# A change to a kernel

A Trainium2 kernel in raw Bass. Each change is traced through the code before it is run; then its result is given, and at the end why.

## The inputs

From the reference program:

~~~python
D_MODEL = 1024
BATCH = 1
SEQ = 128
DEPTH = 2
DEC_BATCH = 1
DEC_SEQ = 256
PAST_LEN = 128
GRID_W = 64
N_EVEN = (DEPTH + 1) // 2
N_ODD = DEPTH // 2
EPS = 1e-6
GLA_HEADS = 4
GLA_DK = 64
GLA_DV = 128
GLA_LOWRANK = 16
GLA_GATE_TEMP = 16.0
GLA_CHUNK = 64
ATT_HEADS = 8
ATT_KV_HEADS = 2
ATT_GROUP = ATT_HEADS // ATT_KV_HEADS
ATT_HD = 64
WINDOW = 128
ATT_BLOCK = 128
ROPE_BASE = 10000.0
ROPE_AXIS_DIMS = ATT_HD // 2
NEG = -1e30
IN_WIDTHS = (GLA_HEADS * GLA_DK, GLA_HEADS * GLA_DK, GLA_HEADS * GLA_DV, GLA_HEADS * GLA_DV,
             ATT_HEADS * ATT_HD, ATT_KV_HEADS * ATT_HD, ATT_KV_HEADS * ATT_HD, 2 * GLA_LOWRANK)
IN_WIDTH = sum(IN_WIDTHS)
IN_SPLITS = tuple(int(v) for v in np.cumsum(IN_WIDTHS)[:-1])
MIX_WIDTH = GLA_HEADS * GLA_DV + ATT_HEADS * ATT_HD
RWKV_HEAD = 64
RWKV_HEADS = D_MODEL // RWKV_HEAD
W_LORA = 64
A_LORA = 64
G_LORA = 128
RWKV_LN_EPS = 64e-5
N_GROUPS = 4
EXP_PER_GROUP = 4
N_EXPERTS = N_GROUPS * EXP_PER_GROUP
TOP_K = 2
~~~

The reference program's inputs, by name, type and shape:

~~~text
x_prompt: float32 [1, 128, 1024]
x_sample: float32 [1, 256, 1024]
c: float32 [1, 1024]
cache_attn_k: float32 [1, 1, 128, 2, 64]
cache_attn_v: float32 [1, 1, 128, 2, 64]
state_gla: float32 [1, 1, 2, 4, 64, 128]
state_rwkv: float32 [1, 1, 2, 16, 64, 64]
c_ctx: float32 [1024]
ada_w: float32 [2, 1024, 6144]
ada_b: float32 [2, 6144]
norm_mix: float32 [2, 1024]
norm_ffn: float32 [2, 1024]
norm_out: float32 [1024]
ev_w_in: float32 [1, 1024, 2336]
ev_w_out: float32 [1, 1024, 1024]
gla_dec_w: float32 [1, 2, 16, 256]
gla_dec_b: float32 [1, 2, 256]
gla_norm: float32 [1, 128]
att_sink: float32 [1, 8]
rw_mu: float32 [1, 6, 1024]
rw_wr: float32 [1, 1024, 1024]
rw_wk: float32 [1, 1024, 1024]
rw_wv: float32 [1, 1024, 1024]
rw_wo: float32 [1, 1024, 1024]
rw_w0: float32 [1, 2, 1024]
rw_w1: float32 [1, 2, 1024, 64]
rw_w2: float32 [1, 2, 64, 1024]
rw_a0: float32 [1, 2, 1024]
rw_a1: float32 [1, 2, 1024, 64]
rw_a2: float32 [1, 2, 64, 1024]
rw_g1: float32 [1, 1024, 128]
rw_g2: float32 [1, 128, 1024]
rw_kk: float32 [1, 1024]
rw_ka: float32 [1, 1024]
rw_rk: float32 [1, 16, 64]
rw_lnx_w: float32 [1, 1024]
rw_lnx_b: float32 [1, 1024]
moe_w_grp: float32 [2, 1024, 4]
moe_b_grp: float32 [2, 4]
moe_w_exp: float32 [2, 1024, 16]
moe_b_exp: float32 [2, 16]
moe_w_gate: float32 [2, 16, 1024, 512]
moe_w_up: float32 [2, 16, 1024, 512]
moe_w_down: float32 [2, 16, 512, 1024]
~~~

## The kernel

This version passes the check below. Parts that the changes do not touch are left out, as marked.

~~~python
from contextlib import ExitStack
import numpy as np
import concourse.bass as bass
from concourse import mybir
F32 = mybir.dt.float32
I32 = mybir.dt.int32
U32 = mybir.dt.uint32
ALU = mybir.AluOpType
ACT = mybir.ActivationFunctionType
AX = mybir.AxisListType.X
P = 128
D = 1024
KC = D // P
CTX, LAT = 128, 256
T = CTX + LAT
STREAMS = ((0, 0, CTX), (1, CTX, T))
TILE = 2048
RING = 6
MC = 6 * KC
HD = 64
CH = 64
NCH = T // CH
GH, GV = 4, 128
AH, AKV = 8, 2
LR = 16
# ... lines 26 to 31 stand in the diff
LN_EPS = 64e-5
HALF_DECAY = float(np.exp(-0.5))
N_ADA = 2 * MC // 2
QUAD = 4
# ... lines 36 to 60 left out
V_DECB = V_GNORM + 1
V_N = V_DECB + 4
LEVELS = (1, 2, 4, 8, 16, 32)
C_ID = 0
C_ONES = C_ID + P
# ... lines 66 to 78 left out
C_TINY = C_PERM + HD
C_EPS = C_TINY + 1
C_KEEP4 = C_EPS + 1
C_N = C_KEEP4 + 12
def constants():
# ... lines 84 to 117 left out
    row = (t // 64).astype(np.float32)[None, :] * freqs[:, None]
# ... lines 119 to 124 left out
    for half in (0, 32):
# ... lines 126 to 138 left out
        self.eng, self.sem, self.past, self.n, self.at = eng, sem, past, 0, 0
# ... lines 140 to 142 left out
    def inc(self, ins):
        ins.then_inc(self.sem, 1)
        self.n += 1
# ... lines 146 to 151 left out
        self.at = i * per
# ... lines 153 to 155 left out
        self.at = 0
def build(nc, xT, cst, rcst, vec, sinkr, ckT, cv, zgla, zrwkv, wrt, brt, dec2, wa2, wstream,
          yT, kT_out, vT_out, gla_out, rwkv_out):
    ctx = ExitStack()
    def sb(name, words):
        return ctx.enter_context(nc.sbuf_tensor(name, [P, words], F32))
    def sem(name):
        return ctx.enter_context(nc.semaphore(name))
    def lent(name):
        return nc.alloc_semaphore(name=name)
    with ctx:
        ring = sb("ring", RING * TILE)
        XT_ = sb("XT", KC * T)
        HT_ = sb("HT", KC * T)
        C = sb("consts", C_N)
        V = sb("vecs", V_N)
# ... lines 172 to 174 left out
        A = sb("arena", ARENA)
        ps = ctx.enter_context(nc.psum_tensor("ps", [P, 8 * 512], F32))
        XT = XT_[:, :].rearrange("p (k t) -> p k t", k=KC)
        HT = HT_[:, :].rearrange("p (k t) -> p k t", k=KC)
        mod = MOD[:, :].rearrange("p (l a k c) -> p l a k c", l=2, a=6, k=KC)
        gain = GAIN[:, :].rearrange("p (l w k c) -> p l w k c", l=2, w=2, k=KC)
        ident = C[:, C_ID:C_ID + P]
        ones = C[:, C_ONES:C_ONES + P]
        heads = C[:, C_HEADS:C_HEADS + P]
        def bank(b, cols=T, at=0):
            return ps[:, b * 512 + at:b * 512 + at + cols]
        def area(at, words, **dims):
            v = A[:, at:at + words]
            if not dims:
                return v
            names = " ".join(dims)
            return v.rearrange(f"p ({names}) -> p {names}", **dims)
        w_in = [sem(f"weight_tile_in_slot{i}") for i in range(RING)]
        w_used = sem("weight_tiles_used")
# ... lines 194 to 216 left out
        def tile_in(pe, n, i=0):
            pe.wait_ge(w_in[n % RING], i * 16 + 16 * (n // RING + 1))
        def tile(n, **dims):
            names = " ".join(dims)
            return ring[:, n % RING * TILE:(n % RING + 1) * TILE].rearrange(f"p ({names}) -> p {names}", **dims)
        def linear(pe, at, chunks, rhs, ready, freed, rhs_wait=None, last_of=2, first=0):
# ... lines 223 to 240 left out
        dve_o, act_o = Order(nc.vector, s_dve), Order(nc.scalar, s_act)
# ... lines 242 to 283 left out
        s_sq, s_ss, s_var, s_sd, s_rs, s_xn = (sem("squares_ready"), sem("square_sums_ready"), sem("variance_ready"),
                                               sem("std_ready"), sem("rstd_ready"), sem("normalised_ready"))
# ... lines 286 to 288 left out
        with nc.Block() as block:
# ... lines 290 to 293 left out
            def _(act):
# ... lines 295 to 311 left out
                for k in range(KC):
                    act.wait_ge(s_xn, k + 1)
                    for c, a, b in STREAMS:
                        act_o.inc(act.activation(HT[:, k, a:b], HT[:, k, a:b], ACT.Identity,
                                                 bias=mod[:, 0, 0, k, c:c + 1], scale=gain[:, 0, 0, k, c:c + 1]))
# ... lines 317 to 499 left out
        S = area(at_tmp, 3 * T, b=3, t=T)
# ... lines 501 to 538 left out
                def mix(u):
                    h, b = units[u]
                    kv = h // (AH // AKV)
                    pe.wait_ge(s_ptc, u + 1)
                    if u >= 2:
                        pe.wait_ge(s_aoc, u - 1)
                    vs = [VR[:, 0, HD * kv:HD * kv + HD]] if b < 0 else \
                        [CV[:, kv, :], VR[:, 1, HD * kv:HD * kv + HD], VR[:, 2, HD * kv:HD * kv + HD]]
                    o = bank(5 + u % 2, P)[HD * (h % 2):HD * (h % 2) + HD]
                    for a, v in enumerate(vs):
                        mm = pe.matmul(o, v, PTR[:, u % 2, P * a:P * a + P], start=a == 0, stop=a == len(vs) - 1)
                    mm.then_inc(s_ao, 1)
# ... lines 551 to 655 left out
        with nc.Block() as block:
# ... lines 657 to 683 left out
            def _(dve):
# ... lines 685 to 718 left out
                for s in range(3):
                    if s == 0:
                        ada_dve(dve, gla_quads[1], 4 + gla_quads[1] % 2)
                    more = len(lanes_at(s + 1))
# ... lines 723 to 745 left out
            def _(act):
# ... lines 747 to 761 left out
                for s in range(4):
                    if s < 3:
                        more = len(lanes_at(s + 1))
# ... lines 765 to 846 left out
        with nc.Block() as block:
# ... lines 848 to 851 left out
            def _(dve):
                of = [OF[:, d].rearrange("p h t -> p (h t)") for d in range(2)]
                sg, ot = SG.rearrange("p h t -> p (h t)"), OT[:, 0:4].rearrange("p h t -> p (h t)")
                half = [slice(2 * T * x, 2 * T * x + 2 * T) for x in range(2)]
# ... lines 856 to 866 left out
            def _(act):
# ... lines 868 to 872 left out
                for x in range(2):
                    half = SQ4[:, 2 * T * x:2 * T * x + 2 * T]
# ... lines 875 to 897 left out
        SQ, SQS, RSD = area(14443, KC * T, k=KC, t=T), area(0, T), area(T, T)
        RSN = area(ARENA - T, T)
        mixer0_sems = [s_kg, s_placed, s_kdr, s_dk, s_in, s_in_ev, s_side, s_rows, s_ldp, s_rope, s_free, s_z, s_l, s_zv, s_tot, s_b, s_e, s_qk, s_am, s_ams, s_zin, s_go, s_gz, s_goc, s_gzc, s_go2, s_gsq, s_gss, s_gv, s_gsd]
        def out_block(l, at, src, end, name, done=()):
# ... lines 902 to 939 left out
        def moe_block(l, at, end, squares):
# ... lines 941 to 947 left out
            RW = area(r0 + 240, 3 * 64, a=3, e=64)
# ... lines 949 to 955 left out
            OFFI = A[:, r0 + 549:r0 + 549 + NE].bitcast(I32)
# ... lines 957 to 966 left out
            (s_rw, s_lg, s_m, s_ex, s_mk, s_rk, s_gu, s_silu, s_hid, s_dn, s_acc, s_ord, s_nss, s_nrs, s_nxn, s_nma, s_nmd,
             s_lt, s_ltt, s_ht, s_hr, s_sl, s_sct, s_cnt, s_pf, s_tp, s_tf, s_wr) = router_sems = tuple(lent(tag + n) for n in (
# ... lines 969 to 976 left out
            TOK = area(b0, KC * (SLOTS + CAP), k=KC, s=SLOTS + CAP)
            o1 = b0 + KC * (SLOTS + CAP)
            ROWE = area(o1, 2 * D, b=2, d=D)
            o2 = o1 + 2 * D
            o3 = o2 + 3 * D
            YR = area(o3, 6 * D, x=2, a=3, d=D)
# ... lines 983 to 989 stand in the diff
            ROWAT = area(o5 + 18, 6, x=2, a=3)
            G12I = A[:, o5 + 24:o5 + 30].bitcast(U32)
            SELL = area(o5 + 30, 6 * CAP, y=2, a=3, s=CAP)
            GH = area(o5 + 30 + 6 * CAP, 2 * T, y=2, t=T)
            ZROW = area(o5 + 30 + 6 * CAP + 2 * T, D)
            o6 = o5 + 30 + 6 * CAP + 2 * T + D
# ... lines 996 to 1003 stand in the diff
                "last_selections_stored", "mixed_rows_turned", "mixed_rows_added", "last_products_ready",
                "state_chunks_ready"))
            norm = norms[0]
            norms[0] += 1
            GB = area(b0, NE * T, e=NE, t=T)
# ... lines 1009 to 1016 stand in the diff
                    "sorted_rows_in3", "sorted_rows_in4", "sorted_rows_in5"))
            rows = nc.dram_tensor(tag + "rows", (SLOTS + CAP + 1, D), F32).ap()
            def route_sp(sp):
# ... lines 1020 to 1024 left out
            def route_pe(pe):
# ... lines 1026 to 1028 left out
                pe.matmul(bank(7), ones, SQ[:, KC - 1, :], start=False, stop=True).then_inc(s_nss, 1)
# ... lines 1030 to 1053 left out
                pe.matmul(bank(0, 4 * NE), ones, CU.rearrange("p a e -> p (a e)"), start=False, stop=True).then_inc(s_rk, 1)
# ... lines 1055 to 1062 left out
            def route_act(act):
                act.wait_ge(s_nss, 1)
                act_o(act.activation(RSD, bank(7), ACT.Ln, bias=C[:, C_EPS:C_EPS + 1], scale=1.0 / D))
                act.activation(RSD, RSD, ACT.Exp, scale=-0.5).then_inc(s_nrs, 1)
                for k in range(KC):
                    if k in BY_DVE:
                        continue
                    act.wait_ge(s_nxn, k + 1)
                    for c, x0, x1 in STREAMS:
                        last = act.activation(HT[:, k, x0:x1], HT[:, k, x0:x1], ACT.Identity,
                                              bias=mod[:, l, 3, k, c:c + 1], scale=gain[:, l, 1, k, c:c + 1])
# ... lines 1074 to 1081 stand in the diff
                act.wait_ge(s_m, 1)
                for a in range(3):
                    act_o.inc(act.activation(RW[:, a, 44:48], LG[:, a, 0:4], ACT.Exp, bias=RW[:, a, 40:41],
                                             accum_out=RW[:, a, 48:49]))
                    act_o.inc(act.activation(RW[:, a, 49:50], RW[:, a, 38:39], ACT.Exp, bias=RW[:, a, 39:40]))
                act_o.wait()
# ... lines 1088 to 1094 stand in the diff
                dve_o.inc(dve.memset(CU[:, 0, :], 0.0))
                dve_o.inc(dve.memset(TOK[:, :, SLOTS:SLOTS + CAP], 0.0))
                dve.wait_ge(s_nrs, 1)
                for k in range(KC):
                    x = dve.tensor_tensor(HT[:, k, :], XT[:, k, :], RSD, ALU.mult)
# ... lines 1100 to 1162 left out
                dve.tensor_copy(S12I, S12).then_inc(s_sl, 1)
                dve.wait_ge(s_ex, 1)
                x1, den = RW[:, :, 49:50], RW[:, :, 53:54]
# ... lines 1166 to 1172 left out
                dve_o(dve.tensor_tensor(by_group, gb, F1.unsqueeze(2).broadcast_to([P, 3, NG, EPG]), ALU.mult))
                dve.sem_inc(s_sl, 1)
            with nc.Block() as block:
                @block.sync
# ... lines 1177 to 1183 stand in the diff
                def gathered_pe(pe):
                    def turn_mixed(a):
                        pe.wait_ge(s_y, a + 1)
                        if a == 2:
                            pe.wait_ge(s_t0a, 1)
                        for k in range(KC):
                            mm = pe.transpose(mixed(a, k), YR[:, 0, a, P * k:P * k + P], ident)
                        mm.then_inc(s_t0, 1)
                    def turn_sorted():
                        pe.wait_ge(s_sell, 1)
                        for y in range(2):
                            for a in range(3):
                                mm = pe.transpose(bank(6 + y, P, P * a)[0:CAP], SELL[:, y, a, :], ident)
                        mm.then_inc(s_turn_l, 1)
                        for g in range(12):
                            b, half = divmod(g, 2)
                            if half == 0:
                                pe.wait_ge(s_rin[b], 16)
                            if g == 2:
                                pe.wait_ge(s_gh, 1)
                            if g >= 4:
                                pe.wait_ge((s_hg, s_hd)[half], b - 1)
                            for x in range(4):
# ... lines 1207 to 1263 stand in the diff
                                  stop=True).then_inc(s_fin, 1)
                def gathered_act(act):
                    act.wait_ge(s_sl, 1)
                    act.wait_ge(s_zr, 48)
                    act.sem_inc(s_rout, 32)
                    def sorted_stored():
                        act.wait_ge(s_turn_l, 1)
                        act.activation(GH[0:CAP], ps[0:CAP, 3072:4096].rearrange("p (y t) -> p y t", y=2)[:, :, 0:T],
                                       ACT.Copy).then_inc(s_gh, 1)
                        for b in range(6):
                            act.wait_ge(s_ga, 2 * b + 1)
# ... lines 1275 to 1310 stand in the diff
                    order(dve.tensor_scalar(rowat, s12, OFF[:, NE - 2:NE - 1], None, ALU.is_lt))
                    order(dve.scalar_tensor_tensor(out=rowat, in0=s12, scalar=-float(ZERO_AT), in1=rowat,
                                                   op0=ALU.add, op1=ALU.mult))
                    order(dve.tensor_scalar(rowat, rowat, float(ZERO_AT), None, ALU.add))
                    order.inc(dve.tensor_copy(G12I, rowat))
                    order(dve.tensor_scalar(G14.rearrange("p x a -> p (x a)"), s12, OFF[:, NE - 1:NE], None, ALU.is_lt))
# ... lines 1317 to 1319 left out
                    order.wait()
                    for y in range(2):
# ... lines 1322 to 1326 left out
                        order.wait()
                        order(dve.tensor_tensor(SELL[:, y], SELL[:, y], SEL2, ALU.add))
                    dve.sem_inc(s_sell, 1)
                    def sorted_stored():
                        for b in range(6):
                            dve.wait_ge(s_ga, 2 * b + 2)
                            dve.tensor_copy(TOK[:, 4:8, P * b:P * b + P],
                                            bank(TURN_BANKS[(2 * b + 1) % 4], 512).rearrange("p (k t) -> p k t", k=4)
                                            ).then_inc(s_hd, 1)
                    def mix(a):
                        dve.wait_ge(s_yin[a], 32 * l + 32)
                        order(dve.tensor_scalar(YR[:, 0, a, :], YR[:, 0, a, :], RW[:, a, 54:55], None, ALU.mult))
                        dve.scalar_tensor_tensor(out=YR[:, 0, a, :], in0=YR[:, 1, a, :], scalar=RW[:, a, 55:56],
                                                 in1=YR[:, 0, a, :], op0=ALU.mult, op1=ALU.add).then_inc(s_y, 1)
                    def add_mixed(a):
                        c = int(a > 0)
                        dve.wait_ge(s_t0, a + 1)
                        for m in range(KC):
                            x = XT[:, m, P * a:P * a + P]
                            order.inc(dve.scalar_tensor_tensor(out=x, in0=mixed(a, m), scalar=mod[:, l, 5, m, c:c + 1],
# ... lines 1347 to 1382 stand in the diff
                        dve.sem_inc(s_fa, 1)
                def gathered_pool(pool):
                    pool.wait_ge(s_sl, 1)
                    for a in range(3):
                        pool.wait_ge(s_hr, a + 1)
                        for x in range(2):
                            pool.indirect_dma_start(tokens, bass.IndirectOffsetOnAxis(ap=S12I[:, x, a:a + 1], axis=0),
                                                    HR[:, a, :], None).then_inc(s_sct, 16)
                    pool.wait_ge(s_sct, 96)
                    for b in range(6):
                        pool.dma_start(RB[:, b, :], tokens[P * b:P * b + P]).then_inc(s_rin[b], 16)
                    pool.wait_ge(s_sell, 1)
                    pool.wait_ge(s_rout, (NE - KEPT) * 16 + 32)
# ... lines 1396 to 1405 left out
                def general_pe(pe):
                    pe.wait_ge(s_sl, 2)
                    pe.wait_ge(s_tf, 2)
                    for a in range(3):
                        mm = pe.transpose(bank(1, P, P * a)[0:NE], GATES[:, a, :], ident)
                    mm.then_inc(s_tr, 1)
                    pe.wait_ge(s_sgt, 1)
                    for e in range(NE):
                        if e >= 4:
                            pe.wait_ge(s_hg, e - 3)
                        pe.matmul(bank(4 + e % 4), ident[0:NE, e:e + 1].broadcast_to([NE, P]), GT[0:NE, :],
                                  start=True, stop=True).then_inc(s_ga, 1)
                    pe.wait_ge(s_hg, NE)
# ... lines 1419 to 1450 stand in the diff
                    act.activation(GT[0:NE, :], bank(1)[0:NE], ACT.Copy).then_inc(s_sgt, 1)
                    for e in range(NE):
                        act.wait_ge(s_ga, e + 1)
                        act.activation(GB[:, e, :], bank(4 + e % 4), ACT.Copy).then_inc(s_hg, 1)
                    with act.Fori(0, NE) as e:
                        for f in range(4):
                            act.wait_ge(s_gu, e * 4 + (f + 1))
                            act.wait_ge(s_hid, e * 4 + (f + 1))
                            act.activation(SL[:, f % 2, :], bank(2 * (f % 2)), ACT.Silu).then_inc(s_silu, 1)
                def general_dve(dve):
                    order = Order(dve, s_ord)
                    order(dve.memset(ACC, 0.0))
                    dve.sem_inc(s_hid, 2)
                    dve.sem_inc(s_acc, 4)
                    dve.wait_ge(s_hg, NE)
                    with dve.Fori(0, NE) as e:
                        order.enter(e, 4)
                        for f in range(4):
                            dve.wait_ge(s_silu, e * 4 + (f + 1))
# ... lines 1470 to 1474 left out
                        for m in range(8):
                            dve.wait_ge(s_dn, e * 8 + (m + 1))
# ... lines 1477 to 1479 left out
                    for m in range(KC):
# ... lines 1481 to 1484 left out
                        order.wait()
                        dve.sem_inc(s_fa, 1)
                def by_load(eng, gathered, general):
                    eng.wait_ge(s_cnt, 1)
                    most = eng.value_load(CNTI[0:1, 0:1])
                    with eng.If(most < CAP + 1):
                        gathered(eng)
                    with eng.Else():
                        general(eng)
                def square_sums_pe(pe):
                    for m in range(KC):
                        pe.wait_ge(s_sq, norm * KC + m + 1)
                        mm = pe.matmul(bank(6), ones, SQ[:, m, :], start=m == 0, stop=m == KC - 1)
                    mm.then_inc(s_ss, 1)
                def squares_act(act):
                    act.preload_act_table_set("natural_log_exp_and_others")
                    for m in range(KC):
                        act.wait_ge(s_fa, m + 1)
                        act.activation(SQ[:, m, :], XT[:, m, :], ACT.Square).then_inc(s_sq, 1)
                    act.wait_ge(s_ss, norm + 1)
                    act_o(act.activation(RSD, bank(6), ACT.Ln, bias=C[:, C_EPS:C_EPS + 1], scale=1.0 / D))
                    act.activation(RSN, RSD, ACT.Exp, scale=-0.5).then_inc(s_sd, 1)
                @block.tensor
                def _(pe):
                    route_pe(pe)
                    by_load(pe, gathered_pe, general_pe)
                    square_sums_pe(pe)
# ... lines 1512 to 1523 left out
            return router_sems + expert_sems + last_sems
# ... lines 1525 to 1554 left out
        EW = area(take(4 * NCH), 4 * NCH, b=2, d=2, n=NCH)
# ... lines 1556 to 1596 left out
        LEFT_BANKS, RIGHT_BANKS, SIDE = (3, 7), (4, 5), 6
# ... lines 1598 to 1608 left out
        def next_states(s, g):
            w, more = len(lanes_at(s)), len(lanes_at(s + 1))
# ... lines 1611 to 1614 left out
        def next_state(s, g, a):
            more = len(lanes_at(s + 1))
# ... lines 1617 to 1627 left out
        def sigmoids_act(act, j, banks, us):
            for u in us:
                act.wait_ge(s_lo, j * 4 + (u + 1))
                act.activation(dt((LDF, KKAF)[u // 2])[:, u % 2], bank(banks[u]), ACT.Sigmoid,
                               bias=pair_vec(j, u)).then_inc(s_sg, 1)
# ... lines 1633 to 1636 left out
        def root_act(act, j, at=SIDE):
# ... lines 1638 to 1695 left out
        def norm_pe(pe, j, at=SIDE):
# ... lines 1697 to 1699 left out
        with nc.Block() as block:
# ... lines 1701 to 1721 left out
            def _(dve):
# ... lines 1723 to 1728 left out
                for x, mu in enumerate(MIX):
                    if x >= 2:
                        dve.wait_ge(s_pj, done[x])
                    for k in range(KC):
                        if x == 0 and k % 4 == 0:
                            half = slice(k, k + 4)
# ... lines 1735 to 1861 left out
        with nc.Block() as block:
# ... lines 1863 to 1979 left out
            def matrices_dve(dve, c, j, b):
# ... lines 1981 to 2008 left out
                for n in range(1, NLEV + 1):
# ... lines 2010 to 2022 left out
                    for d in range(2):
                        dve.wait_ge(s_lr, c * NLL + (2 * n - 1 + d))
                        if n == NLEV:
                            for g in range(2):
                                rows, at = slice(HD * g + 32 * d, HD * g + 32 * d + 32), 32 * (1 - d)
# ... lines 2028 to 2078 left out
            def side_pe(pe, at, c, j, b):
# ... lines 2080 to 2097 left out
                if at in ((3, 0), (3, 2), (4, 0)):
# ... lines 2099 to 2105 left out
                    order = [n for s in range(4) for a, d, n in lanes_at(s)]
# ... lines 2107 to 2251 left out
def tiles_of(w, width=256):
    k, n = w.shape
    return w.reshape(k // P, P, n // width, width).transpose(2, 1, 0, 3).reshape(n // width, P, -1)
def lay_out(i):
# ... lines 2256 to 2268 left out
    pair = [f["rw_w0"][0, 0], f["rw_w0"][0, 1], f["rw_a0"][0, 0], f["rw_a0"][0, 1], f["rw_kk"][0], f["rw_ka"][0],
# ... lines 2270 to 2289 left out
    for l in range(2):
        for n, t in enumerate(f["ada_w"][l].reshape(QUAD, 2, P, 6, QUAD * 256).transpose(3, 0, 2, 1, 4).reshape(-1, P, TILE)):
            w[ada_tile(6 * l + n // QUAD, n % QUAD)] = t
    w_in = np.zeros((D, 2560), np.float32)
    w_in[:, :IN_W] = f["ev_w_in"][0]
    w[AT_IN:AT_ADA_LATE] = tiles_of(w_in)
    w[AT_OUT:AT_MOE0] = tiles_of(f["ev_w_out"][0])
# ... lines 2297 to 2305 stand in the diff
        w[value_tile(n)] = t
    lora = np.concatenate([f["rw_w1"][0, 0], f["rw_w1"][0, 1], f["rw_a1"][0, 0], f["rw_a1"][0, 1]], 1)
    w[AT_LORA] = tiles_of(lora)[0]
    w[AT_GATE, :, :D] = tiles_of(f["rw_g1"][0], P)[0]
    w[AT_GATE, :, D:] = f["rw_g2"][0]
    w[AT_WO:AT_MOE1] = tiles_of(f["rw_wo"][0])
# ... lines 2312 to 2329 left out
~~~

## The check

Each version is built for the chip and then run in the instruction-level simulator with its race detector on. The run must end, and the outputs must be finite and agree with the reference within bounds. A version can fail by a data race, a semaphore race, a deadlock, NaN or inf, wrong values, a read of memory that it has not written, or a refusal by the build. The simulator fills memory that was never written with NaN and refuses most reads of bytes that still belong to an earlier tile. The race detector takes semaphore waits and drains, with what follows from them, as order. Queue order serves between TensorE's matmuls and transposes, except in the row-tile case below; on another engine it does not order a compute instruction's write after an earlier compute instruction's read, whatever the distance. It also counts as data races, when nothing orders them, two engines on one PSUM bank and 32-partition quadrant, reads included; two matmuls from different row tiles of one tiling mode into one bank and quadrant; and two Pool instructions in which different Q7 cores both read or both write the same 16 partitions, the cores being counted from each operand's start partition. A wait on an engine's compute instruction covers its earlier compute instructions. Most reads of SBUF or PSUM bytes last written under another tensor's name are refused, padding included.

## Change 1, to the kernel above

~~~diff
--- before.py
+++ after.py
@@ -26,6 +26,8 @@
 IN_W = 2336
 NE, NG, EPG, FE = 16, 4, 4, 512
 CAP = 96
+MANY, FEW = 64, 32
+GU = 256 + 128
 ARENA = 30880
 SLOTS = 2 * T
 EPS = 1e-6
@@ -983,7 +985,6 @@
             RB = area(o3, 6 * D, b=6, d=D)
             o4 = o3 + 6 * D
             HIDG = area(o4, 4 * CAP, f=4, s=CAP)
-            SLG = area(o4 + 4 * CAP, 2 * CAP, b=2, s=CAP)
             o5 = o4 + 6 * CAP + 6
             FROM = area(o5, 12, y=2, x=2, a=3)
             G14 = area(o5 + 12, 6, x=2, a=3)
@@ -996,8 +997,10 @@
             SEL2 = area(o6, 3 * CAP, a=3, s=CAP)
             FSEL = area(o6 + 3 * CAP, 3 * CAP, a=3, s=CAP)
             FRANK = area(o6 + 9 * CAP, 3, a=3, u=1)
-            FTOK = ROWE[:, 0, 0:KC * CAP].rearrange("p (k s) -> p k s", k=KC)
-            assert o6 + 9 * CAP + 6 <= ARENA - T - 6
+            o7 = o6 + 9 * CAP + 6
+            HIDR = area(o7, 2 * GU, h=2, c=GU)
+            TOKE = area(o7 + 2 * GU, KC * CAP, k=KC, s=CAP)
+            assert o7 + 2 * GU + KC * CAP <= ARENA - T - 6
             ZERO_AT, KEPT = SLOTS + CAP, 2
             s_zc, s_zr, s_sell, s_turn_l, s_gh, s_t0, s_t0a, s_fin, s_fa = last_sems = tuple(lent(tag + n) for n in (
                 "zero_rows_cleared", "zero_rows_out", "last_selections_ready", "last_selections_turned",
@@ -1009,8 +1012,9 @@
             HID = area(b0 + NE * T, 4 * T, f=4, t=T)
             SL = area(b0 + (NE + 4) * T, 2 * T, b=2, t=T)
             GT = area(b0 + (NE + 6) * T, T)
-            (s_ga, s_hg, s_hd, s_tr, s_sgt, s_ou, s_ous, s_rout, s_y, *s_rin) = expert_sems = tuple(
+            (s_tok, s_tt, s_tts, s_ousa, s_ga, s_hg, s_hd, s_tr, s_sgt, s_ou, s_ous, s_rout, s_y, *s_rin) = expert_sems = tuple(
                 lent(tag + n) for n in (
+                    "expert_tokens_ready", "hidden_rows_turned", "turned_hidden_rows_stored", "expert_rows_stored_by_act",
                     "turned_blocks_ready", "blocks_stored_by_act", "blocks_stored_by_dve",
                     "turned_ready", "turned_gates_stored", "expert_rows_ready", "expert_rows_stored", "expert_rows_out",
                     "token_rows_mixed", "sorted_rows_in0", "sorted_rows_in1", "sorted_rows_in2",
@@ -1074,8 +1078,8 @@
                     last.then_inc(s_nma, 1)
                 act.wait_ge(s_zc, 1)
                 for x in range(3):
-                    at, n = SLOTS - KEPT * CAP + P * x, min(P, (KEPT + 1) * CAP + 1 - P * x)
-                    act.dma_start(rows[at:at + n], ZROW[0:n]).then_inc(s_zr, 16)
+                    row, n = SLOTS - KEPT * CAP + P * x, min(P, (KEPT + 1) * CAP + 1 - P * x)
+                    act.dma_start(rows[row:row + n], ZROW[0:n]).then_inc(s_zr, 16)
                 for a in range(3):
                     act.wait_ge(s_ht, a + 1)
                     act.activation(HR[:, a, :], ps[:, 512 + 1024 * a:512 + 1024 * a + 1024], ACT.Copy).then_inc(s_hr, 1)
@@ -1088,7 +1092,8 @@
                 act.sem_inc(s_ex, 1)
                 for j in range(2):
                     act.wait_ge(s_tp, j + 1)
-                    act.activation(ROWE[:, 0, 4 * j * CAP:(4 * j + 4) * CAP], bank(2 + j, 4 * CAP), ACT.Copy).then_inc(s_tf, 1)
+                    act.activation(TOKE[:, 4 * j:4 * j + 4, :], bank(2 + j, 4 * CAP).rearrange("p (k s) -> p k s", k=4),
+                                   ACT.Copy).then_inc(s_tf, 1)
             def route_dve(dve):
                 dve.memset(ZROW, 0.0).then_inc(s_zc, 1)
                 dve_o.inc(dve.memset(MK4[:, 3, :], 0.0))
@@ -1177,7 +1182,7 @@
                 def _(sp):
                     route_sp(sp)
                     stream(sp, end)
-                FINAL_BANKS = (6, 7, 0, 1, 4, 5, 2, 3)
+                FINAL_BANKS = (0, 1, 4, 5, 6, 7, 2, 3)
                 TURN_BANKS = (2, 3, 6, 7)
                 def mixed(a, k):
                     return bank((2, 6, 2)[a] + k // 4, P, P * (k % 4))
@@ -1207,57 +1212,78 @@
                                 k = 4 * half + x
                                 mm = pe.transpose(bank(TURN_BANKS[g % 4], P, P * x), RB[:, b, P * k:P * k + P], ident)
                             mm.then_inc(s_ga, 1)
-                    def pair(i, last=False, first_pair=False):
-                        def sorted_tokens(u):
-                            first = pe.value_load(OFFI[0:1, bass.ds(i * 2 + u, 1)], min_val=0, max_val=SLOTS)
-                            return lambda k: TOK[:, k, bass.ds(first, CAP)]
-                        tokens_of = [lambda k: FTOK[:, k, :], None] if first_pair else [sorted_tokens(u) for u in range(2)]
-                        for u in range(2):
-                            e = i * 2 + u
-                            if first_pair and u == 1:
-                                pe.wait_ge(s_sl, 1)
-                                tokens_of[1] = sorted_tokens(1)
-                                pe.wait_ge(s_hg, 6)
-                                pe.wait_ge(s_hd, 6)
-                            for f in range(4):
-                                pe.wait_ge(s_hid, e * 4 + (f + 1))
-                                for w in range(2):
-                                    n = at + 2 * (f // 2) + w
-                                    if f % 2 == 0:
-                                        tile_in(pe, n, e)
-                                    wt = tile(n, k=KC, c=256)
-                                    for k in range(KC):
-                                        mm = pe.matmul(bank(f % 2, CAP, CAP * w), wt[:, k, f % 2 * P:f % 2 * P + P],
-                                                       tokens_of[u](k), start=k == 0, stop=k == KC - 1)
-                                mm.then_inc(s_gu, 1)
-                            if last and u == 1:
-                                turn_mixed(0)
-                                turn_mixed(1)
-                            pe.wait_ge(s_hid, e * 4 + 5)
-                            for j in range(2):
-                                n = at + 4 + j
-                                tile_in(pe, n, e)
-                                wt = tile(n, f=4, c=512)
-                                pe.wait_ge(s_ous, e * 2 + (j + 1))
-                                for f in range(4):
-                                    if j == 0 and f == 3:
-                                        pe.wait_ge(s_hid, e * 4 + 6)
-                                    mm = pe.matmul(bank(4 + j, 512)[0:CAP], HIDG[:, f, :], wt[:, f, :],
-                                                   start=f == 0, stop=f == 3)
-                                mm.then_inc(s_ou, 1)
-                                if last and u == 1 and j == 0:
-                                    turn_mixed(2)
-                            if first_pair and u == 0:
-                                turn_sorted()
+                    def gate_up(e, h, half):
+                        tile_in(pe, at + 2 * h + half, e)
+                        w = tile(at + 2 * h + half, k=4, w=2, c=256)
+                        for kk in range(4):
+                            k = 4 * half + kk
+                            if (h, half, kk) == (1, 0, 3):
+                                pe.wait_ge(s_hid, e * 2 + 1)
+                            for x in range(2):
+                                pe.matmul(bank(h, 256)[HD * x:HD * x + HD], TOKE[:, k, 0:MANY], w[:, kk, x, :],
+                                          start=k == 0, stop=k == KC - 1)
+                            for x in range(4):
+                                mm = pe.matmul(bank(2 + h, P)[FEW * x:FEW * x + FEW], TOKE[:, k, MANY:CAP],
+                                               w[:, kk, x // 2, x % 2 * P:x % 2 * P + P], start=k == 0, stop=k == KC - 1)
+                        mm.then_inc(w_used, 1)
+                    def turn_hidden(h):
+                        for c in range(2):
+                            pe.transpose(bank(6 + c, MANY), HIDR[HD:P, h, P * c:P * c + P], ident[HD:P, HD:P])
+                            r = slice(HD + FEW * c, HD + FEW * c + FEW)
+                            mm = pe.transpose(bank(6 + c, FEW, MANY), HIDR[r, h, 256:GU], ident[r, r])
+                        mm.then_inc(s_tt, 1)
+                    def down(e, f):
+                        w = tile(at + 4 + f // 2, f=2, c=D)
+                        if f % 2 == 0:
+                            pe.wait_ge(s_tts, e * 2 + (f // 2 + 1))
+                            tile_in(pe, at + 4 + f // 2, e)
+                        for x in range(2):
+                            pe.matmul(bank(4, 512)[HD * x:HD * x + HD], HIDG[:, f, 0:MANY], w[:, f % 2, 512 * x:512 * x + 512],
+                                      start=f == 0, stop=f == 3)
+                        if f == 0:
+                            pe.wait_ge(s_hid, e * 2 + 2)
+                        for x in range(4):
+                            mm = pe.matmul(bank(5, 256)[FEW * x:FEW * x + FEW], HIDG[:, f, MANY:CAP],
+                                           w[:, f % 2, 256 * x:256 * x + 256], start=f == 0, stop=f == 3)
+                        if f % 2:
+                            mm.then_inc(w_used, 1)
+                    def expert(e, last=False):
+                        first = isinstance(e, int) and e == 0
+                        if not first:
+                            pe.wait_ge(s_tok, e)
+                        gate_up(e, 0, 0)
+                        gate_up(e, 0, 1)
+                        gate_up(e, 1, 0)
+                        turn_hidden(0)
+                        gate_up(e, 1, 1)
+                        if not first:
+                            pe.wait_ge(s_ous, e)
+                            pe.wait_ge(s_ousa, e)
+                        down(e, 0)
+                        turn_hidden(1)
+                        down(e, 1)
+                        if last:
+                            turn_mixed(0)
+                        down(e, 2)
+                        down(e, 3)
+                        if last:
+                            turn_mixed(1)
+                            turn_mixed(2)
                     pe.wait_ge(s_tf, 2)
-                    pair(0, first_pair=True)
-                    with pe.Fori(1, NE // 2 - 1) as i:
-                        pair(i)
-                    pair(NE // 2 - 1, last=True)
+                    pe.wait_ge(s_sl, 1)
+                    expert(0)
+                    turn_sorted()
+                    with pe.Fori(1, NE - KEPT) as e:
+                        expert(e)
+                    expert(NE - 2)
+                    expert(NE - 1, last=True)
                     pe.wait_ge(s_gh, 1)
-                    pe.wait_ge(s_ous, 2 * NE + 2)
+                    pe.wait_ge(s_ous, NE)
+                    pe.wait_ge(s_ousa, NE)
                     for n, b in enumerate(FINAL_BANKS):
-                        if b in (2, 3):
+                        if b == 6:
+                            pe.wait_ge(s_t0a, 2)
+                        if b == 2:
                             pe.wait_ge(s_t0a, 3)
                         pe.matmul(bank(b), ROWE[0:CAP, 0, P * n:P * n + P], GH[0:CAP, 0, :], start=True, stop=False)
                         pe.matmul(bank(b), ROWE[0:CAP, 1, P * n:P * n + P], GH[0:CAP, 1, :], start=False,
@@ -1275,36 +1301,42 @@
                             act.activation(TOK[:, 0:4, P * b:P * b + P],
                                            bank(TURN_BANKS[2 * b % 4], 512).rearrange("p (k t) -> p k t", k=4),
                                            ACT.Copy).then_inc(s_hg, 1)
-                    def pair(i, last=False, first_pair=False):
-                        firsts = [act.value_load(OFFI[0:1, bass.ds(i * 2 + u, 1)], min_val=0, max_val=SLOTS)
-                                  for u in range(2)]
-                        for u, first in enumerate(firsts):
-                            e = i * 2 + u
-                            for f in range(4):
-                                act.wait_ge(s_gu, e * 4 + (f + 1))
-                                act.wait_ge(s_hid, e * 4 + (f + 1))
-                                act.activation(SLG[:, f % 2, :], bank(f % 2, CAP), ACT.Silu).then_inc(s_silu, 1)
-                                if f % 2 == 1:
-                                    act.sem_inc(w_used, 2)
-                            for j in range(2):
-                                act.wait_ge(s_ou, e * 2 + (j + 1))
-                                act.sem_inc(w_used, 1)
-                            if first_pair and u == 0:
-                                sorted_stored()
-                            if last:
-                                continue
-                            act.wait_ge(s_ous, e * 2 + 4)
+                    def tokens_in(e):
+                        first = act.value_load(OFFI[0:1, bass.ds(e, 1)], min_val=0, max_val=SLOTS)
+                        act.activation(TOKE, TOK[:, :, bass.ds(first, CAP)], ACT.Copy).then_inc(s_tok, 1)
+                    def expert(e, kept=0, more=True):
+                        for h in range(2):
+                            act.wait_ge(w_used, e * 6 + (at + 2 * h + 2))
+                            act.activation(HIDR[HD:P, h, 0:256], bank(h, 256)[0:HD], ACT.Silu)
+                            act.activation(HIDR[HD:P, h, 256:GU], bank(2 + h, P)[0:HD], ACT.Silu).then_inc(s_silu, 1)
+                        if more:
+                            tokens_in(e + 1)
+                        act.wait_ge(w_used, e * 6 + (at + 6))
+                        if not kept:
                             act.wait_ge(s_rout, e * 16 + 32)
-                            act.dma_start(rows[bass.ds(first, CAP), :], ROWE[0:CAP, u, :]).then_inc(s_rout, 16)
-                    pair(0, first_pair=True)
-                    with act.Fori(1, NE // 2 - 1) as i:
-                        pair(i)
-                    pair(NE // 2 - 1, last=True)
+                        for x in range(4):
+                            last = act.activation(ROWE[MANY:CAP, kept, 256 * x:256 * x + 256],
+                                                  bank(5, 256)[FEW * x:FEW * x + FEW], ACT.Copy)
+                        last.then_inc(s_ousa, 1)
+                    def rows_out(e):
+                        first = act.value_load(OFFI[0:1, bass.ds(e, 1)], min_val=0, max_val=SLOTS)
+                        act.wait_ge(s_ous, e + 1)
+                        act.wait_ge(s_ousa, e + 1)
+                        act.dma_start(rows[bass.ds(first, CAP), :], ROWE[0:CAP, 0, :]).then_inc(s_rout, 16)
+                    expert(0, more=False)
+                    rows_out(0)
+                    sorted_stored()
+                    act.wait_ge(s_hg, 6)
+                    act.wait_ge(s_hd, 6)
+                    tokens_in(1)
+                    with act.Fori(1, NE - KEPT) as e:
+                        expert(e)
+                        rows_out(e)
+                    expert(NE - 2)
+                    expert(NE - 1, kept=1, more=False)
                 def gathered_dve(dve):
                     order = Order(dve, s_ord)
                     s12, rowat = (v.rearrange("p x a -> p (x a)") for v in (S12, ROWAT))
-                    dve.sem_inc(s_hid, 2)
-                    dve.sem_inc(s_ous, 2)
                     for y in range(2):
                         order.inc(dve.tensor_scalar(FROM[:, y].rearrange("p x a -> p (x a)"), s12,
                                                     OFF[:, NE - 2 + y:NE - 1 + y], None, ALU.subtract))
@@ -1347,36 +1379,40 @@
                                                                in1=x, op0=ALU.mult, op1=ALU.add))
                         order.wait()
                         dve.sem_inc(s_t0a, 1)
-                    def pair(i, last=False, first_pair=False):
-                        for u in range(2):
-                            e = i * 2 + u
-                            for f in range(4):
-                                dve.wait_ge(s_silu, e * 4 + (f + 1))
-                                dve.tensor_tensor(HIDG[:, f, :], SLG[:, f % 2, :], bank(f % 2, CAP, CAP),
-                                                  ALU.mult).then_inc(s_hid, 1)
-                                if last and u == 1 and f in (1, 2):
-                                    for a in range(2 * f - 2, f + 1):
-                                        mix(a)
-                            if last and u == 1:
-                                add_mixed(0)
-                                add_mixed(1)
-                            dve.wait_ge(s_rout, e * 16 + 16)
-                            for j in range(2):
-                                dve.wait_ge(s_ou, e * 2 + (j + 1))
-                                dve.wait_ge(s_ous, e * 2 + (j + 1))
-                                dve.tensor_copy(ROWE[0:CAP, u, 512 * j:512 * j + 512], bank(4 + j, 512)[0:CAP]).then_inc(s_ous, 1)
-                                if last and u == 1 and j == 0:
-                                    add_mixed(2)
-                            if first_pair and u == 0:
-                                sorted_stored()
-                    pair(0, first_pair=True)
-                    with dve.Fori(1, NE // 2 - 1) as i:
-                        pair(i)
-                    pair(NE // 2 - 1, last=True)
-                    for m, at in enumerate(FINAL_BANKS):
+                    def expert(e, kept=0, last=False):
+                        for h in range(2):
+                            dve.wait_ge(s_silu, e * 2 + (h + 1))
+                            for b, x in ((h, HIDR[HD:P, h, 0:256]), (2 + h, HIDR[HD:P, h, 256:GU])):
+                                hid = dve.tensor_tensor(x, x, bank(b, GU - 256 if b > 1 else 256)[HD:P], ALU.mult)
+                            hid.then_inc(s_hid, 1)
+                            dve.wait_ge(s_tt, e * 2 + (h + 1))
+                            dve.tensor_copy(HIDG[:, 2 * h:2 * h + 2, :],
+                                            ps[:, 3072:4096].rearrange("p (f s) -> p f s", f=2)[:, :, 0:CAP]
+                                            ).then_inc(s_tts, 1)
+                            if last:
+                                for a in range(h, 2 * h + 1):
+                                    mix(a)
+                        if last:
+                            add_mixed(0)
+                        dve.wait_ge(w_used, e * 6 + (at + 6))
+                        if not kept:
+                            dve.wait_ge(s_rout, e * 16 + 32)
+                        for x in range(2):
+                            copy = dve.tensor_copy(ROWE[0:MANY, kept, 512 * x:512 * x + 512], bank(4, 512)[HD * x:HD * x + HD])
+                        copy.then_inc(s_ous, 1)
+                        if last:
+                            add_mixed(1)
+                            add_mixed(2)
+                    expert(0)
+                    sorted_stored()
+                    with dve.Fori(1, NE - KEPT) as e:
+                        expert(e)
+                    expert(NE - 2)
+                    expert(NE - 1, kept=1, last=True)
+                    for m, b in enumerate(FINAL_BANKS):
                         dve.wait_ge(s_fin, m + 1)
                         for c, x0, x1 in STREAMS:
-                            order.inc(dve.scalar_tensor_tensor(out=XT[:, m, x0:x1], in0=bank(at)[:, x0:x1],
+                            order.inc(dve.scalar_tensor_tensor(out=XT[:, m, x0:x1], in0=bank(b)[:, x0:x1],
                                                                scalar=mod[:, l, 5, m, c:c + 1], in1=XT[:, m, x0:x1],
                                                                op0=ALU.mult, op1=ALU.add))
                         order.wait()
@@ -1419,32 +1455,30 @@
                     with pe.Fori(0, NE) as e:
                         for f in range(4):
                             pe.wait_ge(s_hid, e * 4 + (f + 1))
+                            if f % 2 == 0:
+                                for half in range(2):
+                                    tile_in(pe, at + f + half, e)
+                            wt = [tile(at + f // 2 * 2 + half, k=4, w=2, c=256) for half in range(2)]
                             for w in range(2):
-                                n = at + 2 * (f // 2) + w
-                                if f % 2 == 0:
-                                    tile_in(pe, n, e)
-                                wt = tile(n, k=KC, c=256)
                                 for k in range(KC):
-                                    mm = pe.matmul(bank(2 * (f % 2) + w), wt[:, k, f % 2 * P:f % 2 * P + P], HT[:, k, :],
-                                                   start=k == 0, stop=k == KC - 1)
+                                    mm = pe.matmul(bank(2 * (f % 2) + w), wt[k // 4][:, k % 4, w, f % 2 * P:f % 2 * P + P],
+                                                   HT[:, k, :], start=k == 0, stop=k == KC - 1)
                             mm.then_inc(s_gu, 1)
                             if f % 2 == 1:
                                 pe.wait_ge(s_gu, e * 4 + (f + 1))
                                 pe.sem_inc(w_used, 2)
                         pe.wait_ge(s_hid, e * 4 + 6)
+                        for half in range(2):
+                            tile_in(pe, at + 4 + half, e)
+                        wt = [tile(at + 4 + half, f=2, c=D) for half in range(2)]
                         for m in range(8):
-                            n = at + 4 + m // 4
-                            if m % 4 == 0:
-                                tile_in(pe, n, e)
                             pe.wait_ge(s_acc, e * 8 + (m + 1))
-                            wt = tile(n, f=4, c=512)
                             for f in range(4):
-                                mm = pe.matmul(bank(4 + m % 4), wt[:, f, m % 4 * P:m % 4 * P + P], HID[:, f, :],
+                                mm = pe.matmul(bank(4 + m % 4), wt[f // 2][:, f % 2, P * m:P * m + P], HID[:, f, :],
                                                start=f == 0, stop=f == 3)
                             mm.then_inc(s_dn, 1)
-                            if m % 4 == 3:
-                                pe.wait_ge(s_dn, e * 8 + (m + 1))
-                                pe.sem_inc(w_used, 1)
+                        pe.wait_ge(s_dn, e * 8 + 8)
+                        pe.sem_inc(w_used, 2)
                 def general_act(act):
                     act.wait_ge(s_zr, 48)
                     act.wait_ge(s_tr, 1)
@@ -2297,9 +2331,9 @@
     for l, at in ((0, AT_MOE0), (1, AT_MOE1)):
         for e in range(NE):
             t = at + 6 * e
-            w[t:t + 4:2] = tiles_of(f["moe_w_gate"][l, e])
-            w[t + 1:t + 4:2] = tiles_of(f["moe_w_up"][l, e])
-            w[t + 4:t + 6] = tiles_of(f["moe_w_down"][l, e], 512)
+            both = np.stack([f["moe_w_gate"][l, e], f["moe_w_up"][l, e]], 1)
+            w[t:t + 4] = both.reshape(2, 4, P, 2, 2, 256).transpose(4, 0, 2, 1, 3, 5).reshape(4, P, TILE)
+            w[t + 4:t + 6] = f["moe_w_down"][l, e].reshape(2, 2, P, D).transpose(0, 2, 1, 3).reshape(2, P, TILE)
     for n, name in enumerate(("rw_wr", "rw_wk")):
         w[AT_RKV + 4 * n:AT_RKV + 4 * n + 4] = tiles_of(f[name][0])
     for n, t in enumerate(tiles_of(f["rw_wv"][0])):
~~~

### Trace

1. The hunks, in order.
 - Constants: `MANY, FEW = 64, 32`, `GU = 384`.
 - Arena: `SLG` and `FTOK` go; `HIDR` (768 words) and `TOKE` (768 words) come at `o7`; the assert moves.
 - Four semaphores: `s_tok, s_tt, s_tts, s_ousa`.
 - Route: `at` becomes `row`; expert 0's tokens go to `TOKE`.
 - `FINAL_BANKS` is reordered.
 - PE: `pair` becomes `gate_up`, `turn_hidden`, `down`, `expert`, on banks 0-3, 6-7 and 4-5.
 - ACT and DVE: new `expert` bodies, one `ROWE` slot for stored experts, `w_used` now incremented by PE.
 - The general path and `lay_out` follow a new weight layout.

2. Weight layout. `both` is [1024, 2, 512], reshaped to (half, kk, p, w, h, c) and transposed to (h, half, p, kk, w, c). Tile 2h+half read as `k=4, w=2, c=256` matches `tile(at + 2 * h + half, ...)`. Down reshapes to (j, f, p, D), then (j, p, f, D), matching `tile(at + 4 + f // 2, f=2, c=D)`. The general path reads `wt[k // 4][:, k % 4, w, ...]` of tiles 2(f//2)+half, and `wt[f // 2][:, f % 2, P * m:...]`. These agree.

3. Space. From `b0`: TOK 6912, ROWE 2048, 3D 3072, 6D 6144, 582, 2398, 870 give `o7 = b0 + 22026`; with 1536 more the end is `b0 + 23562`. The limit is 30880 - 384 - 6 = 30490, so `b0` may be at most 6928. The line that sets `b0` is left out, so the margin cannot be formed. The router's small tables that are printed lie within some 600 words of `r0`, which suggests a much smaller base, but this stays a residual risk, as does the semaphore total.

4. Expert shapes. For each h, bank h holds gate of tokens 0-63 on partitions 0-63 and up on 64-127. Bank 2+h holds tokens 64-95: gate columns 0-127 on partitions 0-31 and 128-255 on 32-63, up likewise on 64-127. ACT moves silu(gate) from 0-63 to `HIDR[HD:P]`, and DVE multiplies by `[HD:P]` of the bank, with one PSUM input and equal starts. Transposes give banks 6+c columns 0-63 and 64-95, so `HIDG[:, 2h+c, 0:96]`. Down's `bank(4)[64x]` goes to `ROWE[0:64, 512x]`, `bank(5)[32x]` to `ROWE[64:96, 256x]`. Only written halves of `HIDR` are read.

5. Do row tiles collide in banks 6 and 7? The 64-row transposes sit at row 64 for both c. The 32-row ones sit at row 64 into bank 6 and row 96 into bank 7. Within one tiling mode each bank sees one row tile; turning c into the bank is what keeps rows 64 and 96 apart. The Trainium skill's tensor-engine page admits row and column positions 0/32/64/96, so `ident[r, r]` at 96 and outputs at 96 are legal. Gate, up and down contract over all 128 partitions, so only column tiles differ there.

6. Accumulation bits. The PSUM page says `first_mm` clears the bank over the quadrants written. Interleaved groups in banks 0-5 occupy different quadrants, each with its own `start`. Transposes in between go to banks 6 and 7, and in the last expert those of `turn_mixed(0)` to banks 2 and 3, whose groups are closed. No partial sum is lost.

7. Entry, e=0. HR reads covered banks 1-6 and the `s_tf` copies banks 2-3; `pe.wait_ge(s_tf, 2)` waits on ACT instructions issued after them all. `pe.wait_ge(s_sl, 1)`, moved to the front, waits on DVE's routing. `TOKE` is fully written by the two copies (2 × 4 × 96).

8. PE against DVE, e=0. `w_used` reaches at+2 after h=0; ACT makes `s_silu`=1; DVE makes `s_hid`=1; PE meets it at kk=3 of `gate_up(0,1,0)` and transposes, `s_tt`=1. DVE copies, `s_tts`=1; `down(0,0)` waits for that. It then needs `s_hid`=2, which DVE gives before waiting on `s_tt`=2, so `turn_hidden(1)` follows without a cycle. `down(0,2)` needs `s_tts`=2. Banks 6-7 are thus read before each rewrite.

9. Middle trip, e=5. Banks 0-3 are rewritten only after `s_hid`=10, waited in expert 4. DVE read after `s_silu`, so ACT's reads are covered too. Banks 4/5 need `s_ous`, `s_ousa` ≥ 5: five experts, one increment each. `tokens_in(6)` overwrites `TOKE` after `w_used` = at+34, the count after all four gate_up tiles of expert 5. `HIDR` of expert 5 is written after `w_used` = at+32, which PE reached after expert 4's transposes and `s_hid`. `HIDG` 0-1 is rewritten after `s_tt`=11, issued behind expert 4's downs.

10. `w_used` base. The absolute value `at` must hold on entry. `stream` and the earlier consumers are left out; expert increments are six per expert in tile order, all on PE here. `tile_in(..., e)` adds 16 per expert, six tiles per six slots. The printed lines show no contradiction.

11. Stores. `s_rout` starts at 32; `rows_out(e)` follows a wait for 16e+32, so only one DMA is in flight and overlapping row windows are ordered. ACT and DVE both wait 16e+32 before refilling `ROWE[:, 0]`. Expert 14 waits 256 = 32 + 14·16, the Pool's `(NE - KEPT) * 16 + 32`. Expert 15 uses slot 1, which no other expert uses. `FROM` y=0,1 stands for experts 14 and 15, matching.

12. Sorted turn. After expert 0, banks 6-7 are free by `s_tts`=2, banks 2-3 by `s_hid`=2. Does expert 1 overwrite banks 2-3 and 6-7 before blocks 4 and 5 are read? `expert(1)` waits `s_tok`≥1, and ACT issues `tokens_in(1)` only after `s_hg`=6 and `s_hd`=6. That closes both this bank reuse and `TOK`'s readiness, replacing the removed PE waits. `s_sell` is issued by DVE before its `expert(0)`, so no deadlock.

13. Last expert. DVE runs mix(0) after h=0, mix(1), mix(2) after h=1, then `add_mixed(0)`, which needs `turn_mixed(0)`. PE issues that after `down(15,1)`, needing `s_tts`=31, `s_hid`=32 and `s_y`=1, all earlier on DVE. Banks 2-3 have been read by `s_hid`=32. `turn_mixed(1)` on 6-7 follows `s_tts`=32; `turn_mixed(2)` waits `s_t0a`=1. DVE's wait for at+96 depends only on down. No cycle.

14. Final banks: 0-1 by `s_hid`=32; 4-5 by `s_ous`, `s_ousa` = 16; 6-7 by `s_t0a`=2; 2-3 by `s_t0a`=3. The rename to `b` in DVE's final loop matters: a local `at` there would shadow the tile index used by `expert`; the new line avoids it.

15. Weighing. No fault is found in the printed lines. The riskiest access is the small-row transposes into banks 6-7, closed by `bank(6 + c, FEW, MANY)` together with the `s_tts` wait. What stays open is the unseen `b0`, the semaphore total and the `w_used` base. The forecast is a pass.

Verdict before the run: it passes the check (chance of passing: 77 in 100).

### Result

The version failed with a data race.

~~~text
PsumBankConflict: PSUM bank conflict (core 0): PE WRITE(ps) and the earlier DVE READ(ps) both use PSUM bank 6, partitions 0-31, and nothing orders them: the earlier instruction is DVE instruction #550 and engine PE is only synchronized with DVE instructions through #542.
Prior Instruction I-4505 : DVE TensorScalarPtr out=[dt.float32@XT_set+1664:[[3072, 128], [1, 256]]] in=[dt.float32@ps_set+3200:[[4096, 128], [1, 256]], dt.float32@mod_set+89:[[192, 128], [1, 1]], dt.float32@XT_set+1664:[[3072, 128], [1, 256]]] op0=AluOpType.mult reverse0=False op1=AluOpType.add reverse1=False apply_transpose=False is_tensor_scalar_addr=False is_scalar_tensor_tensor=True is_tensor_tensor_scan=False negate_second_output=False  update:S[moe0_dve_order]++1
Current Instruction I-3859 :  PE Matmult wait:S[squares_ready]>=9 out=[dt.float32@ps_set+3072:[[4096, 128], [1, 384]]] in=[dt.float32@arena_set+14443:[[30880, 128], [1, 384]], dt.float32@consts_set+128:[[3310, 128], [1, 128]]] start_tensor_calc=True stop_tensor_calc=False tile_size=(128, 128) tile_position=(0, 0) 
~~~

## Trying a fix

The message's read is DVE's: XT offset 1664 = 4·384 + 128 is m=4, second stream, and ps offset 3200 is bank 6, column 128. The write is PE's first `square_sums_pe` matmul, into `bank(6)`. Its `s_sq` wait of 9 covers one ACT square, which needs only `s_fa` = 1, the end of m=0. At two DVE instructions per m, that is #542; m=4 ends at #550. The new `FINAL_BANKS` moved bank 6 from first to fifth, so m=0 no longer releases it. A repair that keeps the new bank order and the sums in bank 6 must order m=4's reads before the first sum. A PE wait on `s_fa` at bank 6's place keeps both the new bank order and the sums' bank; moving the sums to bank 0 would touch two functions.

~~~diff
--- before.py
+++ after.py
@@ -1527,4 +1527,5 @@
                         general(eng)
                 def square_sums_pe(pe):
+                    pe.wait_ge(s_fa, FINAL_BANKS.index(6) + 1)
                     for m in range(KC):
                         pe.wait_ge(s_sq, norm * KC + m + 1)
~~~

The wait is for 5, so PE has DVE through #550 before it writes bank 6. DVE needs only `s_fin`, which PE has already issued, so no cycle arises; the general path's eight `s_fa` increments satisfy it too. No space or semaphore is added, and `s_fa` is separate for each layer's tag. The remaining risk is a second fault later, in layer 1 or left-out code that relies on the old order. Chance of passing: 88 in 100.

The patched version passed the check.

The run confirms that the wait closes the reported fault and that no later fault stops the check; the patched version was not run on a chip. It cures the fault and keeps the new bank order. It gives up an overlap: the first four sums can no longer start before DVE ends m=4. Putting bank 6 first in `FINAL_BANKS` again is another place, untried. That the tag differs per layer rests on a left-out line.

## Why change 1 failed

The rule is the check's: two engines on one PSUM bank and quadrant need an order between them. A semaphore chain orders the trip that it counts and the trips before it, but no later one. Before the change the first trip of DVE's final loop was the one that read the bank of the sums, so the existing chain through ACT protected it.

A chip would be exposed too. The Trainium skill's PSUM page says that a collision raises an error and that colliding reads return wrong data. A `start=True` matmul could also overwrite the product before DVE reads it (not run).

The trace in hindsight. Step 1 noted that "`FINAL_BANKS` is reordered". Step 14 then checked only the way into each bank: "0-1 by `s_hid`=32; 4-5 by `s_ous`, `s_ousa` = 16; 6-7 by `s_t0a`=2". It did not ask who next writes each bank that DVE's final loop reads. No step visited `square_sums_pe`, which is printed in full in the unchanged code.

Reading its `pe.wait_ge(s_sq, norm * KC + m + 1)` and `bank(6)` beside `act.wait_ge(s_fa, m + 1)` and the new tuple would have shown the fault.

Step 15's "No fault is found in the printed lines" was therefore wrong, and so was its choice of the small-row transposes as the riskiest access. The arena sum, the `w_used` counts and the `s_rout` total of 256 recount correctly, and the message contradicts none of them.

To carry over. When a change reorders the PSUM banks that a loop uses, find for each bank the next code, changed or not, that uses it from another engine, and check that its first access is ordered after the loop trip that now uses that bank.
